# A change to a kernel

A Trainium2 kernel in raw Bass. Each change is traced through the code before it is run; then its result is given, and at the end why.

## The inputs

From the reference program:

~~~python
D_MODEL = 1024
BATCH = 1
SEQ = 512
DEPTH = 1
CHUNK = 64
A_HEADS = D_MODEL // 128
A_HEAD_DIM = 64
A_LEFT_CHUNKS = 8
A_BAND = A_LEFT_CHUNKS + 1
A_MAX_REL = 128
B_HEADS = D_MODEL // 128
B_Q_LORA = D_MODEL // 4
B_KV_LORA = D_MODEL // 8
B_NOPE = 64
B_ROPE = 32
B_V_DIM = 64
B_QK_DIM = B_NOPE + B_ROPE
ROPE_THETA = 10000.0
Q_BLOCK = 128
A_WIDTH = A_HEADS * A_HEAD_DIM
B_WIDTH = B_HEADS * B_V_DIM
D_MIX = A_WIDTH + B_WIDTH
IN_COLS = 3 * A_WIDTH + B_Q_LORA + B_KV_LORA + B_ROPE
D_FF = ((8 * D_MODEL // 3 + 127) // 128) * 128
EPS = 1e-6
NEG_INF = -1e30
CONV_WIDTH = D_MODEL // 2
RWKV_WIDTH = D_MODEL - CONV_WIDTH
RWKV_HEAD = 64
RWKV_HEADS = RWKV_WIDTH // RWKV_HEAD
CONV_K = 31
DECAY_LORA = 64
A_LORA = 64
GATE_LORA = 160
D_FF_2 = 2816
FFN_CONV_K = 3
N_RWKV_IN = 3 * RWKV_WIDTH + DECAY_LORA + A_LORA + GATE_LORA
N_IN = 2 * CONV_WIDTH + N_RWKV_IN
RMS_EPS = 1e-6
LN_EPS = 1e-5
LNX_EPS = 64e-5
_drawn_inputs = setup_inputs
def setup_inputs(seed=0):
    out = dict(first_inputs(seed))
    for name, value in second_inputs(seed + 1).items():
        if name != "x":
            out[name + "_2"] = value
    return out
def setup_inputs(seed=0):
    import zlib
    import numpy as np
    out = dict(_drawn_inputs(seed))
    spreads = {}
    factors = {'mix_norm': 4.59,
     'a_q_norm': 8.0,
     'a_k_norm': 8.0,
     'b_q_lat_norm': 8.0,
     'b_kv_lat_norm': 7.97,
     'b_q_nope_norm': 8.0,
     'b_q_rope_norm': 8.0,
     'b_k_nope_norm': 8.0,
     'b_k_rope_norm': 8.0,
     'ffn2_norm': 2.696,
     'mix_pre_g_2': 2.737,
     'mix_post_g_2': 3.769,
     'conv_dw_b_2': 7.093,
     'conv_ln_g_2': 15.96,
     'conv_ln_b_2': 37.096,
     'w2_2': 5.873,
     'k_k_2': 39.82,
     'k_a_2': 3.992,
     'lnx_g_2': 18.68,
     'lnx_b_2': 50.85,
     'ffn_pre_g_2': 2.869,
     'ffn_post_g_2': 4.144,
     'ffn_dw_b_2': 7.506}
    for name, (base, spread) in spreads.items():
        noise = np.random.default_rng([zlib.crc32(name.encode()), seed]).standard_normal(out[name].shape)
        drawn = base * np.exp(spread * noise) if base else spread * noise
        out[name] = __import__('jax').numpy.asarray(drawn.astype(out[name].dtype))
    for name, factor in factors.items():
        out[name] = (out[name] * factor).astype(out[name].dtype)
    return out
~~~

## The kernel

This version passes the check below. Parts that the changes do not touch are left out, as marked.

~~~python
from contextlib import ExitStack
import numpy as np
import concourse.bass as bass
from concourse import mybir
P = 128
T = 512
NT = T // P
D = 1024
KD = D // P
DFF = 2816
KF = DFF // P
CH = 64
# ... lines 13 to 16 left out
CONV_K = 31
# ... lines 18 to 25 left out
SLABS = [("gu1", 2 * KF), ("down1", 24), ("in1", 16), ("uq", 2), ("ukv", 1), ("out1", 8),
         ("gu2", 2 * KF), ("down2", 24), ("in2", 23), ("out2", 8), ("up", 2 * KF), ("down3", 24)]
def starts(items):
    at, n = {}, 0
    for name, count in items:
        at[name] = n
        n += count
    return at, n
SLAB_AT, N_SLABS = starts(SLABS)
# ... lines 35 to 42 left out
VEC_AT, N_VEC = starts(VEC_COLS)
# ... lines 44 to 47 left out
BOTH_AT, N_BOTH = starts(BOTH_COLS)
BLOCK1_AT, N_BLOCK1 = starts(BLOCK1_COLS)
BLOCK2_AT, N_BLOCK2 = starts(BLOCK2_COLS)
# ... lines 51 to 56 stand in the diff
def recurrence_plan():
    plan, made, unit = {}, 0, 0
    order = [(0, step) for step in RK_STEPS[:-1]] + [(1, RK_STEPS[0]), (0, RK_STEPS[-1])] + [(1, step) for step in RK_STEPS[1:]]
# ... lines 60 to 102 left out
def build(nc, x_in, slabs, ada_in, vec_in, both_in, block1_in, block2_in, rope_in, relb_in, lora_in, g2b_in,
          y_out):
    ctx = ExitStack()
    with ctx:
# ... lines 107 to 120 left out
        vec_t, both_t = place("vec", N_VEC), place("both", N_BOTH)
# ... lines 122 to 129 left out
        xT, h_hi, h_lo = tiles(xT_t, KD), tiles(hi_t, KD), tiles(lo_t, KD)
        w_raw, w_hi, w_lo = (tiles(t, RING, SLAB) for t in (wraw_t, whi_t, wlo_t))
        tmp = tiles(tmp_t, 6)
        act_hi, act_lo = tiles(acth_t, KF), tiles(actl_t, KF)
        def slot(name, at, n, dt=F32, w=T):
# ... lines 135 to 141 left out
        rope, vb, relb = tmp[:, 0:2, :], slot("vb", 34, 4), slot("relb", 38, 2)
        adaw = slot("adaw", 40, 2, w=SLAB)
        probT = slot("probT", 23, 8)
        prob = slot("prob", 31, 3)
# ... lines 146 to 165 left out
        bank = [bank_pair[i // 2][:, T * (i % 2):T * (i % 2) + T] for i in range(8)]
        def vec(k, j=0, n=1):
            return vec_t[:, VEC_AT[k] + j:VEC_AT[k] + j + n]
# ... lines 169 to 178 left out
        n_std, n_rs = small_t[:, 0:4], small_t[:, 4:8]
        both_ms, both_std, both_rs2, both_rs = (small_t[:, 8 + 4 * i:12 + 4 * i] for i in range(4))
        silc, mod_product = tmp_t[:, 2 * T:4 * T], tmp_t[:, 4 * T:6 * T]
        hd_rs = {"lat": small_t[:, 16:28], "main": small_t[:, 28:92], "up": small_t[:, 92:188]}
        gain_q = small_t[:, 200:203]
        row_max, row_nmax, row_sum = small_t[:, 188:192], small_t[:, 192:196], small_t[:, 196:200]
        d_end, omka = small_t[:, 216:232], small_t[:, 232:236]
        sems = {}
        def S(name):
            if name not in sems:
                sems[name] = ctx.enter_context(nc.semaphore(name))
            return sems[name]
# ... lines 191 to 200 left out
        def spread_bank(r):
            return 7 if r >= 11 else 6 if r % 2 == 0 else 4
        def rows(m, g=slice(None)):
# ... lines 204 to 222 stand in the diff
            with sp.Fori(1, N_LOADS // RING) as i:
                for r in range(RING):
                    sp.wait_ge(S("w_split"), i * RING + (r + 1 - RING))
                    sp.dma_start(w_raw[:, r, :], slabs[i * RING + r]).then_inc(S(f"w_raw_in{r}"), 16)
            for j in range(KD):
                sp.wait_ge(S("norm_lo"), 8 * NORMS.index("ffnpost") + j + 1)
                sp.dma_start(y_out[:, j, :], xT[:, j, :]).then_inc(S("y_out"), 16)
            sp.wait_ge(S("y_out"), 16 * KD)
        @block.gpsimd
        def _(pool):
            def split(n, r, loads, first=False):
                pool.wait_ge(S(f"w_raw_in{r}"), loads)
                if not first:
                    pool.wait_ge(S("slab_done"), n + (1 - RING))
# ... lines 237 to 239 left out
                nc.gpsimd.tensor_tensor(w_lo[:, r, :], w_raw[:, r, :], w_hi[:, r, :], ALU.subtract).then_inc(S("w_split"), 1)
# ... lines 241 to 246 left out
        def _(pe):
# ... lines 248 to 252 left out
            def product(out, n, r, act_h, act_l, ks=range(KD), first=0, start=True, stop=True, wait_k=None, at_slab=0):
                pe.wait_ge(S("w_split"), n + 1)
                for i, k in enumerate(ks):
                    if wait_k is not None:
                        wait_k(k)
                    w = slice(P * (at_slab + i), P * (at_slab + i) + P)
                    hi, lo = w_hi[:, r, w], w_lo[:, r, w]
# ... lines 260 to 267 stand in the diff
                            pe.wait_ge(S("w_split"), at + n + 1)
                        if n == 0:
                            wait_k(k)
                        w, r = slice(P * k, P * k + P), (at + n) % RING
# ... lines 272 to 277 stand in the diff
                mm(out, act_h[:, k, tok], w_lo[:, r, w], start=False, stop=False, skip_group_check=True)
                return mm(out, act_l[:, k, tok], w_hi[:, r, w], start=False, stop=stop, skip_group_check=True)
            def stat(out, square, mask, start, width):
                for t in range(NT):
# ... lines 282 to 284 left out
            def spread(out, cols, heads):
                w = P // heads
                for t in range(NT):
# ... lines 288 to 295 left out
            def norm_stats(name):
                if name == "ffnpre":
                    for j in range(KD):
                        pe.wait_ge(S("pre_square"), j + 1)
                        stat(bank[7], tmp[:, j % 4, :], const("ones"), j == 0, 1).then_inc(S("pre_stat"), 1)
                    return
                q = SUMMED.index(name)
                pe.wait_ge(S("norm_acc"), 6 * q + 6)
                stat(bank[7], tmp[:, 4, :], const("ones"), True, 1).then_inc(S("norm_stat"), 1)
                pe.wait_ge(S("norm_square"), 8 * q + 8)
                stat(bank[7], tmp[:, 1, :], const("ones"), False, 1).then_inc(S("norm_stat"), 1)
            def gained_stats():
                pe.wait_ge(S("gained_acc"), 6)
                stat(bank[4], tmp[:, 5, :], const("ones"), True, 1).then_inc(S("gained_stat"), 1)
                pe.wait_ge(S("gained_square"), 8)
                stat(bank[4], tmp[:, 3, :], const("ones"), False, 1).then_inc(S("gained_stat"), 1)
            def norm_spread(name):
                q = NORMS.index(name)
                pe.wait_ge(S("norm_rs"), q + 1)
                spread(bank[6], n_rs, 1).then_inc(S("norm_spread"), 1)
            def after_norm(name):
                q = NORMS.index(name)
                return lambda k: pe.wait_ge(S("norm_lo"), 8 * q + k + 1)
            def gate_up(name, o, norm):
                at = SLAB_AT[name]
                def pair(i, u):
                    pe.wait_ge(S("ff_product"), i * 2 + (o + u + 1))
# ... lines 323 to 329 stand in the diff
                    pair(i, 1)
            def down(name, o, done, done_at, norm):
                at = SLAB_AT[name]
                for m in range(KD):
                    if m >= 4:
                        pe.wait_ge(S(done), done_at + m - 3)
                    elif name == "down3":
                        pe.wait_ge(S("taps"), 2 * KF + m + 1)
                    else:
                        pe.wait_ge(S("ff_product"), o + KF + m // 2 + 1)
                    for s, (k0, k1) in enumerate(DOWN_CUT):
                        n = at + 3 * m + s
# ... lines 342 to 347 stand in the diff
                    pe.wait_ge(S("both_rs"), 1)
                    spread(bank[6], both_rs, 1).then_inc(S("both_spread"), 1)
                    pe.wait_ge(S("norm_rs"), NORMS.index(norm) + 1)
                    spread(bank[5], n_rs, 1).then_inc(S("norm_spread"), 1)
# ... lines 352 to 364 stand in the diff
            def head_spread(cols, heads):
# ... lines 366 to 382 stand in the diff
                    product(bank[m % 4], at + m, (at + m) % RING, h_hi, h_lo).then_inc(S("slab_done"), 1)
                elif m >= 12:
                    pe.wait_ge(S("w_split"), at + m + 1)
                    for k in (2 * (m - 12), 2 * (m - 12) + 1):
                        for t in range(NT):
                            if k == 0:
                                pe.wait_ge(S("in1_raw"), 9 + t)
                            last = turned_passes(bank[t], h_hi, h_lo, k, t, (at + m) % RING, k % 2, k == 0, k == KD - 1)
# ... lines 391 to 394 left out
                    last.then_inc(S("slab_done"), 1)
# ... lines 396 to 403 left out
            for t in range(14):
# ... lines 405 to 417 left out
                pe.wait_ge(S("in1_raw"), 16 + t - 3)
# ... lines 419 to 449 left out
            def scores(s):
                h, q = divmod(s, NT)
                e, j, out = h % 2, (h % 8) // 2, bank[s % 3]
                L, e64 = P * (q + 1), slice(CH * e, CH * e + CH)
                if s == 0:
                    pe.wait_ge(S("hd_applied"), 11)
                    pe.wait_ge(S("in1_raw"), 30)
# ... lines 457 to 461 left out
                if h < 8:
                    mm(out[:, 0:L], qa[e64, j, qs], ka[e64, j, 0:L], start=True, stop=True).then_inc(S("scores"), 1)
                    return
                e32 = slice(32 * (h % 4), 32 * (h % 4) + 32)
                mm(out[:, 0:L], qn[e64, j, qs], kn[e64, j, 0:L], start=True, stop=False, skip_group_check=True)
                mm(out[:, 0:L], qr[e32, (h - 8) // 4, qs], kr[e32, 0, 0:L], start=False, stop=False,
                   skip_group_check=True, tile_position=(32 * (h % 4), 0))
                e1 = slice(32 * (h % 4), 32 * (h % 4) + 1)
# ... lines 470 to 476 stand in the diff
                    last = nc.tensor.transpose(bank[3 + s % 2][:, P * kt:P * kt + P], prob[:, s % 3, P * kt:P * kt + P], ident)
                last.then_inc(S("turned"), 1)
            def values(h):
                pe.wait_ge(S("probT"), NT * h + NT)
                if h % 2 == 0 and h >= 4:
                    pe.wait_ge(S("o_lo"), h // 2 - 1)
                v = va if h < 8 else vb
                for kt in range(NT):
                    last = mm(bank[5 + (h // 2) % 2][CH * (h % 2):CH * (h % 2) + CH, P * kt:T],
                              v[:, kt, CH * (h % 8):CH * (h % 8) + CH], probT[:, NT * (h % 2) + kt, P * kt:T],
                              start=kt == 0, stop=kt == NT - 1, skip_group_check=True)
                last.then_inc(S("values"), 1)
            scores(0)
            for s in range(16 * NT + 2):
                if s + 1 < 16 * NT:
                    scores(s + 1)
                if s >= 2:
                    turn(s - 2)
                    if s % 2 and s <= 27:
                        late_norm((s - 3) // 2)
# ... lines 497 to 513 stand in the diff
            def project(m):
                if m >= 4:
                    pe.wait_ge(S("in2_raw"), m - 3 if m <= 18 else 16 + (m - 19) // 2)
                product(bank[m % 4], at + m, (at + m) % RING, h_hi, h_lo).then_inc(S("slab_done"), 1)
# ... lines 518 to 591 left out
            def recurrence(half):
# ... lines 593 to 661 left out
                for c in range(1, NC - 1):
                    for g in range(2):
# ... lines 664 to 670 left out
                        src = mHD if c == 1 else mS
# ... lines 672 to 733 left out
            for m in range(NT):
                product(bank[m], at + m, (at + m) % RING, h_hi, h_lo, ks=range(4, 8), start=False, at_slab=4,
                        wait_k=(lambda k: pe.wait_ge(S("mix_split"), k + 1)) if m == 0 else None)\
                    .then_inc(S("slab_done"), 1)
            for m in range(4, KD):
                pe.wait_ge(S("mid_a"), m - 3)
                product(bank[m % 4], at + m, (at + m) % RING, h_hi, h_lo).then_inc(S("slab_done"), 1)
# ... lines 741 to 745 left out
            def up_pair(i, u):
                for m in range(2):
                    n = 2 * u + m
                    pe.wait_ge(S("taps"), i * 4 + (n + 1))
                    product(bank[n], i * 4 + (at + n), (at + n) % RING, h_hi, h_lo).then_inc(S("slab_done"), 1)
            first_two(at, after_norm("ffnpre"), lambda n: pe.wait_ge(S("taps"), n + 1))
# ... lines 752 to 757 left out
        def _(act):
            f = nc.scalar.activation
            def norm_squares(name, src, wait=None):
                if name == "ffnpre":
                    for j in range(KD):
# ... lines 763 to 765 left out
                        f(tmp[:, j % 4, :], src[:, j, :], ACT.Square).then_inc(S("pre_square"), 1)
                    act.wait_ge(S("pre_stat"), 8)
                    f(n_std, bank[7][:, 0:4], ACT.Sqrt, bias=EPS, scale=1.0 / D).then_inc(S("norm_std"), 1)
                    return
                q = SUMMED.index(name)
# ... lines 771 to 776 stand in the diff
                    if name == "mixpre":
                        if j >= 3:
                            act.wait_ge(S("gained_acc"), j - 2)
                        f(tmp[:, 2 + j % 2 if j else 5, :], src[:, j, :], ACT.Square, scale=vec("final_norm", j))\
                            .then_inc(S("gained_square"), 1)
                act.wait_ge(S("norm_stat"), 2 * q + 2)
                f(n_std, bank[7][:, 0:4], ACT.Sqrt, bias=EPS, scale=1.0 / D).then_inc(S("norm_std"), 1)
# ... lines 784 to 792 stand in the diff
                        f(h_hi[:, j, :], tmp[:, 4 + j % 2, :], ACT.Copy).then_inc(S("norm_hi"), 1)
            def gate_up(name, o):
# ... lines 795 to 814 stand in the diff
                if a + 2 < 48:
                    act.wait_ge(S("ada_sum"), a + 1)
                    act.dma_start(adaw[:, a % 2, :], ada_in[a + 2]).then_inc(S(f"ada_in{a % 2}"), 16)
# ... lines 818 to 821 left out
            for i, name in enumerate(IN1_RAW + LATENT_RAW):
                act.wait_ge(S("in1_raw"), i + 1 if i < 12 else i + 5)
                if i >= 2:
                    act.wait_ge(S("hd_stat"), i - 1)
                f(tmp[:, i % 2, :], raw[name], ACT.Square).then_inc(S("hd_square"), 1)
                if i < 12:
                    next_modulation(i)
                if i == 3:
                    act.wait_ge(S("hd_stat"), 4)
                    f(hd_rs["lat"][:, 0:4], bank[7][:, 0:4], ACT.Sqrt, bias=EPS, scale=1.0 / 256).then_inc(S("hd_std"), 1)
                    f(hd_rs["lat"][:, 4:8], bank[7][:, 4:8], ACT.Sqrt, bias=EPS, scale=1.0 / 128).then_inc(S("hd_std"), 1)
                    f(hd_rs["lat"][:, 8:12], bank[7][:, 8:12], ACT.Sqrt, bias=EPS, scale=1.0 / 32).then_inc(S("hd_std"), 1)
                if i == 11:
                    act.wait_ge(S("hd_stat"), 12)
                    f(hd_rs["main"], bank[5][:, 0:64], ACT.Sqrt, bias=EPS, scale=1.0 / 64).then_inc(S("hd_std"), 1)
                    for a in range(12, 16):
                        next_modulation(a)
                if i == 21:
                    act.wait_ge(S("hd_stat"), 22)
                    up = hd_rs["up"]
                    f(up[:, 0:32], bank[7][:, 0:32], ACT.Sqrt, bias=EPS, scale=1.0 / 64).then_inc(S("hd_std"), 1)
                    f(up[:, 32:64], bank[7][:, 32:64], ACT.Sqrt, bias=EPS, scale=1.0 / 32).then_inc(S("hd_std"), 1)
                    f(up[:, 64:96], bank[7][:, 64:96], ACT.Sqrt, bias=EPS, scale=1.0 / 64).then_inc(S("hd_std"), 1)
                    act.dma_start(rope, rope_in).then_inc(S("rope_in"), 16)
            def softmax(s):
                h, q = divmod(s, NT)
                L = P * (q + 1)
                act.wait_ge(S("row_nmax"), s + 1)
# ... lines 850 to 856 stand in the diff
            def keep_turned(s):
                h, q = divmod(s, NT)
# ... lines 859 to 861 left out
                n = NT * (h % 2)
                f(probT[:, n:n + q + 1, P * q:P * q + P],
                  bank[3 + s % 2][:, 0:P * (q + 1)].rearrange("p (k c) -> p k c", c=P), ACT.Copy).then_inc(S("probT"), 1)
# ... lines 865 to 879 stand in the diff
                    if q == 3 and h < 6:
                        act.wait_ge(S("row_nmax"), NT * (h + 1))
# ... lines 882 to 886 left out
            out_hi(7)
            norm_squares("ffn2", xT, lambda j: act.wait_ge(S("x_new"), 8 + j + 1))
            act.wait_ge(S("slab_done"), SLAB_AT["gu2"])
            act.dma_start(block2_t[:, :], block2_in).then_inc(S("block2_in"), 16)
            act.dma_start(g2b[0:32, :], g2b_in).then_inc(S("lora_in"), 16)
            norm_hi("ffn2")
            gate_up("gu2", KF)
            norm_squares("mixpre", xT, lambda j: act.wait_ge(S("x_new"), 16 + j + 1))
            for i in range(2):
                act.dma_start(lora[:, i, :], lora_in[:, i, :]).then_inc(S("lora_in"), 16)
            norm_hi("mixpre")
            def raw_in(m):
                act.wait_ge(S("slab_done"), SLAB_AT["in2"] + m + 1)
# ... lines 900 to 903 left out
                f(shift[:, m % 2, 4:516], bank[m % 4][:, :], ACT.Copy).then_inc(S("in2_raw"), 1)
            def move(name, dst, g, half, scale=1.0):
                act.wait_ge(S("rk_mm"), RK_PLAN[half, name, g][0])
                f(rows(dst, g), made_at(half, name, g), ACT.Copy, scale=scale).then_inc(S("rk_" + name), 1)
            def inverse_root(first, eps, scale, ln, done):
                for g in range(2):
                    f(bank[6 + g][:, :], bank[6 + g][:, :], ACT.Ln, bias=eps, scale=scale).then_inc(S(ln), 1)
                for g in range(2):
                    act.wait_ge(S(ln), first + g + 1)
                    f(bank[6 + g][:, :], bank[6 + g][:, :], ACT.Exp, scale=-0.5).then_inc(S(done), 1)
            def lora_outs(n0, n1):
                for n in range(n0, n1):
                    G, i, b = LORA[n]
                    act.wait_ge(S("lora_mm"), n + 1)
                    if i < 2:
                        dst, bias = (rk_w, rk_a)[i][:, G % 2, :], vec(("w0", "a0")[i], G)
                        f(dst, bank[b], ACT.Sigmoid, bias=bias).then_inc(S("lora_out"), 1)
                    else:
                        f(gate[G], bank[b], ACT.Copy).then_inc(S("lora_out"), 1)
            def key_squares(half):
                for g in range(2):
                    act.wait_ge(S("rk_kk"), 2 * half + g + 1)
                    f(tmp[:, g, :], key_at[half][:, g, :], ACT.Square).then_inc(S("rk_ksq"), 1)
# ... lines 927 to 1021 left out
            with act.Fori(0, KF // 2) as i:
                for u in range(2):
                    act.wait_ge(S("up_product"), i * 2 + (u + 1))
                    for m in range(2):
# ... lines 1026 to 1029 left out
                        f(tmp[:, n, :], bank[n][:, :], ACT.Identity, bias=b, scale=w2).then_inc(S("tap2"), 1)
                    act.wait_ge(S("taps"), i * 4 + (4 + 2 * u + 1))
                    f(tmp[:, 2 * u, :], tmp[:, 2 * u, :], ACT.Silu).then_inc(S("up_silu"), 1)
            norm_squares("ffnpost", mid_h, lambda j: act.wait_ge(S("mid_h"), j + 1))
        @block.vector
        def _(dve):
# ... lines 1036 to 1041 left out
            def sum_squares(name, j):
# ... lines 1043 to 1048 left out
                v.tensor_tensor(tmp[:, 4, :], tmp[:, 4, :], tmp[:, j % 2, :], ALU.add).then_inc(S("norm_acc"), 1)
                if name == "mixpre":
# ... lines 1051 to 1053 left out
                    v.tensor_tensor(tmp[:, 5, :], tmp[:, 5, :], tmp[:, 2 + j % 2, :], ALU.add).then_inc(S("gained_acc"), 1)
            def norm_rs(name):
                q = NORMS.index(name)
                dve.wait_ge(S("norm_std"), q + 1)
                v.reciprocal(n_rs, n_std).then_inc(S("norm_rs"), 1)
                if name == "mixpre":
                    dve.wait_ge(S("norm_rs"), q + 1)
                    link(v.tensor_tensor(both_ms, n_rs, n_rs, ALU.mult))
                    dve.wait_ge(S("gained_stat"), 2)
                    v.tensor_tensor(both_ms, both_ms, bank[4][:, 0:4], ALU.mult).then_inc(S("both_ms"), 1)
                    dve.wait_ge(S("both_std"), 1)
                    link(v.reciprocal(both_rs2, both_std))
                    v.tensor_tensor(both_rs, both_rs2, n_rs, ALU.mult).then_inc(S("both_rs"), 1)
# ... lines 1067 to 1072 stand in the diff
                    dve.wait_ge(S("norm_hi"), 8 * HI_AT[name] + j + 1)
                    t = tmp[:, 4 + j % 2, :]
                    if name in shf:
                        v.scalar_tensor_tensor(out=h_lo[:, j, :], in0=t, scalar=shf[name][:, j:j + 1], in1=h_hi[:, j, :],
                                               op0=ALU.add, op1=ALU.subtract).then_inc(S("norm_lo"), 1)
                    else:
                        v.tensor_tensor(h_lo[:, j, :], t, h_hi[:, j, :], ALU.subtract).then_inc(S("norm_lo"), 1)
                for j in range(KD):
                    if j >= 2:
                        lo(j - 2)
                        dve.wait_ge(S("norm_lo"), 8 * NORMS.index(name) + j - 1)
                    v.scalar_tensor_tensor(out=tmp[:, 4 + j % 2, :], in0=xT[:, j, :], scalar=gain[:, j:j + 1], in1=bank[6][:, :],
                                           op0=ALU.mult, op1=ALU.mult).then_inc(S("norm_t"), 1)
                lo(KD - 2)
                lo(KD - 1)
            def norm_add(name, src):
                norm_rs(name)
                for j in range(KD):
                    v.scalar_tensor_tensor(out=src[:, j, :], in0=src[:, j, :], scalar=gp[name][:, j:j + 1], in1=bank[6][:, :],
                                           op0=ALU.mult, op1=ALU.mult).then_inc(S("norm_t"), 1)
                    dve.wait_ge(S("norm_t"), 8 * SCALED_AT[name] + j + 1)
                    v.tensor_tensor(xT[:, j, :], xT[:, j, :], src[:, j, :], ALU.add).then_inc(S("norm_lo"), 1)
            def hidden(i, u, o, product):
                t = tmp[:, 4 + u, :]
                at = i * 2 + u
                dve.wait_ge(S(product), i * 2 + ((o if product == "ff_product" else 0) + u + 3))
                hi = acth_t[:, bass.ds(at * T, T)]
                v.tensor_copy(hi, t).then_inc(S("act_hi"), 1)
# ... lines 1101 to 1111 stand in the diff
                for m in range(KD):
                    sum_squares(norm, m - 1)
# ... lines 1114 to 1130 stand in the diff
                dve.wait_ge(S(f"ada_in{a % 2}"), 16 * (a // 2 + 1))
                if a == 0:
                    dve.wait_ge(S("silu_c"), 1)
                else:
                    dve.wait_ge(S("ada_sum"), a)
                v.tensor_tensor_reduce(out=mod_product, in0=adaw[:, a % 2, :], in1=silc, scale=1.0, scalar=0.0,
                                       op0=ALU.mult, op1=ALU.add, accum_out=mod[:, a:a + 1]).then_inc(S("ada_sum"), 1)
            applied = [0]
            def apply(dst, gain, scale=None):
# ... lines 1140 to 1145 left out
            def split_latent(src, hi, lo):
                link(v.tensor_copy(hi, src))
                v.tensor_tensor(lo, src, hi, ALU.subtract).then_inc(S("cq_split"), 1)
            dest = [cq[:, 0, :], cq[:, 1, :], ckv[:, 0, :], kr[:, 0, :]] + [qa[:, j, :] for j in range(4)] + \
                   [ka[:, j, :] for j in range(4)] + [va[:, t, :] for t in range(NT)]
            link(v.tensor_scalar(gain_q[:, 0:1], vec("a_q_norm"), 64.0 ** -0.5, None, ALU.mult))
            link(v.tensor_scalar(gain_q[:, 1:2], vec("b_q_nope_norm"), 96.0 ** -0.5, None, ALU.mult))
            link(v.tensor_scalar(gain_q[:, 2:3], vec("b_q_rope_norm"), 96.0 ** -0.5, None, ALU.mult))
            for m in range(16):
                if m == 12:
                    modulation(11)
                    dve.wait_ge(S("hd_std"), 4)
                    v.reciprocal(hd_rs["main"], hd_rs["main"]).then_inc(S("hd_rs"), 1)
                    for j in range(4):
                        apply(qa[:, j, :], gain_q[:, 0:1]).then_inc(S("hd_applied"), 1)
                        modulation(12 + j)
# ... lines 1162 to 1168 stand in the diff
                    dve.wait_ge(S("hd_std"), 3)
                    v.reciprocal(hd_rs["lat"], hd_rs["lat"]).then_inc(S("hd_rs"), 1)
                if m == 6:
                    dve.wait_ge(S("hd_spread"), 1)
                    link(v.scalar_tensor_tensor(out=cq[:, 0, :], in0=cq[:, 0, :], scalar=vec("b_q_lat_norm", 0),
                                                in1=bank[6][:, :], op0=ALU.mult, op1=ALU.mult))
                    apply(cq[:, 1, :], vec("b_q_lat_norm", 1)).then_inc(S("hd_applied"), 1)
# ... lines 1176 to 1178 left out
                    apply(ckv[:, 0, :], vec("b_kv_lat_norm")).then_inc(S("hd_applied"), 1)
                    dve.wait_ge(S("hd_applied"), 2)
                    split_latent(ckv[:, 0, :], ckv_hi[:, 0, :], ckv_lo[:, 0, :])
                if m == 8:
                    apply(kr[:, 0, :], vec("b_k_rope_norm")).then_inc(S("hd_applied"), 1)
# ... lines 1184 to 1186 left out
            for t in range(14):
                if t in (2, 5, 13):
                    dve.wait_ge(S("slab_done"), SLAB_AT["uq"] + (2, 5, 13).index(t) + 1)
# ... lines 1190 to 1192 left out
                v.tensor_copy(raw2[t], bank[t % 4][:, :]).then_inc(S("in1_raw"), 1)
                if 1 <= t < 3:
                    apply(ka[:, t + 1, :], vec("a_k_norm")).then_inc(S("hd_applied"), 1)
            dve.wait_ge(S("hd_std"), 7)
            v.reciprocal(hd_rs["up"], hd_rs["up"]).then_inc(S("hd_rs"), 1)
            def late_norm(j):
                if j < 10:
                    if j < 4:
                        dst, gain = qn[:, j, :], gain_q[:, 1:2]
                    elif j < 6:
                        dst, gain = qr[:, j - 4, :], gain_q[:, 2:3]
                    else:
                        dst, gain = kn[:, j - 6, :], vec("b_k_nope_norm")
                    apply(dst, gain).then_inc(S("hd_applied"), 1)
# ... lines 1207 to 1215 left out
                v.tensor_tensor(m, m, tmp[:, 4, :], ALU.add).then_inc(S("roped"), 1)
                dve.wait_ge(S("roped"), k + 1)
            def score_max(s):
                h, q = divmod(s, NT)
                L, c = P * (q + 1), s % 4
# ... lines 1221 to 1223 left out
                if h < 8:
# ... lines 1225 to 1228 left out
                    link(v.tensor_tensor_reduce(out=prob[:, s % 3, 0:L], in0=bank[s % 3][:, 0:L],
                                                in1=relb[:, h % 2, T - L:T], scale=1.0, scalar=LOWEST,
                                                op0=ALU.add, op1=ALU.max, accum_out=row_max[:, c:c + 1]))
                    v.tensor_scalar(row_nmax[:, c:c + 1], row_max[:, c:c + 1], -1.0, None, ALU.mult).then_inc(S("row_nmax"), 1)
                else:
                    v.tensor_reduce(row_nmax[:, c:c + 1], bank[s % 3][:, 0:L], AXX, ALU.max, negate=True)\
                        .then_inc(S("row_nmax"), 1)
# ... lines 1236 to 1247 stand in the diff
            for s in range(16 * NT + 3):
                if s < 16 * NT:
                    score_max(s)
                if 1 <= s <= 16 * NT:
                    normalise(s - 1)
# ... lines 1253 to 1256 left out
                if s >= 3:
                    h, q = divmod(s - 3, NT)
# ... lines 1259 to 1262 left out
            link(v.tensor_tensor(mod, mod, vec("ada_b", 0, 48), ALU.add))
            v.scalar_tensor_tensor(out=gs["mixpre"], in0=mod[:, 8:16], scalar=1.0, in1=vec("mix_pre_g", 0, 8),
                                   op0=ALU.add, op1=ALU.mult).then_inc(S("gain_made"), 1)
            dve.wait_ge(S("gain_made"), 1)
            v.tensor_tensor(gs["mixpre"], gs["mixpre"], vec("final_norm", 0, 8), ALU.mult)
            v.scalar_tensor_tensor(out=gs["ffnpre"], in0=mod[:, 32:40], scalar=1.0, in1=vec("ffn_pre_g", 0, 8),
                                   op0=ALU.add, op1=ALU.mult)
# ... lines 1270 to 1276 stand in the diff
            norm_split("mixpre", gs["mixpre"])
            v.memset(tmp_t[:, 2 * T:2 * T + 4], 0.0)
            v.memset(tmp_t[:, 2 * T + 516:2 * T + 520], 0.0).then_inc(S("shift_zero"), 1)
            link(v.tensor_scalar(omka, vec("k_a", 0, 4), -1.0, 1.0, ALU.mult, ALU.add))
            def shifted(m, dst, rows_=slice(0, P)):
                raw = shift[:, m % 2, :]
                dve.wait_ge(S("in2_raw"), m + 1)
                link(v.tensor_tensor(dst, raw[rows_, 3:515], raw[rows_, 4:516], ALU.subtract))
                v.scalar_tensor_tensor(out=dst, in0=dst, scalar=vec("mu", m)[rows_, :], in1=raw[rows_, 4:516],
# ... lines 1286 to 1297 left out
            def prepare(half, g):
                G = 2 * half + g
# ... lines 1300 to 1302 left out
                v.tensor_tensor(mO2[:, g, :], mO1[:, g, :], rk_w[:, g, :], ALU.subtract).then_inc(S("rk_cum"), 1)
# ... lines 1304 to 1315 left out
            def bonus(half, g):
                G = 2 * half + g
# ... lines 1318 to 1320 left out
            def convolve(n):
                for k, j in taps[:n]:
                    w, src = vec("conv_w", CONV_K * j + k), conv_in[:, j, 2 + k:2 + k + T]
# ... lines 1324 to 1417 left out
            def out(half):
                r_ = of_half(rk_r, half)
                for g in range(2):
                    G = 2 * half + g
# ... lines 1422 to 1458 left out
            def mix_split(j):
                src = conv_out[:, j, :] if j < 4 else rk_r[:, j - 4, :]
# ... lines 1461 to 1591 left out
~~~

## The check

Each version is built for the chip and then run in the instruction-level simulator with its race detector on. The run must end, and the outputs must be finite and agree with the reference within bounds. A version can fail by a data race, a semaphore race, a deadlock, NaN or inf, wrong values, a read of memory that it has not written, or a refusal by the build. The simulator fills memory that was never written with NaN and refuses most reads of bytes that still belong to an earlier tile.

## Change 1, to the kernel above

~~~diff
--- before.py
+++ after.py
@@ -51,6 +51,7 @@
 HI_AT = {"ffn1": 0, "mix": 1, "ffn2": 2, "mixpre": 3, "ffnpre": 4}
 SCALED_AT = {"ffn1": 0, "mix": 1, "ffn2": 2, "mixpre": 3, "mixpost": 4, "ffnpre": 5, "ffnpost": 6}
 NORMS = ["ffn1", "mix", "ffn2", "mixpre", "mixpost", "ffnpre", "ffnpost"]
+LATE = ["ffn1", "mix", "ffn2"]
 SUMMED = [n for n in NORMS if n != "ffnpre"]
 RK_STEPS = ["tv", "tk tb tq", "ar+p0 mr+mt", "q0", "q1 p1", "x", "p2+r1", "q2", "r2 q3", "r3", "rt1 y1", "r4",
             "rt2 y2", "r5", "w+z", "g+rho", "hd", "y", "d"]
@@ -204,19 +205,13 @@
             return m[:, g, :].rearrange("p (c t) -> p c t", c=NC)
         def every_chunk(t64):
             return t64.unsqueeze(1).to_broadcast([P, NC, CH])
-        def wait_normed(engine, s):
-            if s < 8 * NT:
-                engine.wait_ge(S("a_normed"), s + 1)
-            else:
-                engine.wait_ge(S("b_normed"), s - 8 * NT + 1)
         block = ctx.enter_context(nc.Block())
         @block.sync
         def _(sp):
+            for dst, src in ((both_t, both_in), (vec_t, vec_in)):
+                sp.dma_start(dst[:, :], src).then_inc(S("tables_in"), 16)
             for h in range(2):
                 sp.dma_start(xT[:, 4 * h:4 * h + 4, :], x_in[:, 4 * h:4 * h + 4, :]).then_inc(S(f"x_in{h}"), 16)
-                if h == 0:
-                    for dst, src in ((both_t, both_in), (vec_t, vec_in)):
-                        sp.dma_start(dst[:, :], src).then_inc(S("tables_in"), 16)
             for r in range(RING):
                 sp.dma_start(w_raw[:, r, :], slabs[r]).then_inc(S(f"w_raw_in{r}"), 16)
             sp.dma_start(block1_t[:, :], block1_in).then_inc(S("block1_in"), 16)
@@ -260,8 +255,10 @@
                     a, b = start and i == 0, stop and i == len(ks) - 1
                     last = passes(out, hi, lo, act_h[:, first + k, :], act_l[:, first + k, :], a, b)
                 return last
-            def first_two(at, wait_k, wait_bank):
+            def first_two(at, wait_k, wait_bank, late=None):
                 for k in range(KD):
+                    if late and k == 5:
+                        norm_stats(late)
                     for n in range(2):
                         if k == 0:
                             wait_bank(n)
@@ -272,6 +269,8 @@
                         last = passes(bank[n], w_hi[:, r, w], w_lo[:, r, w], h_hi[:, k, :], h_lo[:, k, :], k == 0, k == KD - 1)
                         if k == KD - 1:
                             last.then_inc(S("slab_done"), 1)
+                if late:
+                    norm_spread(late)
             def turned_passes(out, act_h, act_l, k, t, r, half, start, stop):
                 tok, w = slice(P * t, P * t + P), slice(T * half, T * half + T)
                 mm(out, act_h[:, k, tok], w_hi[:, r, w], start=start, stop=False, skip_group_check=True)
@@ -323,7 +322,7 @@
                     for m in range(2):
                         n = 2 * u + m
                         product(bank[n], i * 4 + (at + n), (at + n) % RING, h_hi, h_lo).then_inc(S("slab_done"), 1)
-                first_two(at, after_norm(norm), lambda n: pe.wait_ge(S("ff_product"), o + 1))
+                first_two(at, after_norm(norm), lambda n: pe.wait_ge(S("ff_product"), o + 1), norm)
                 pair(0, 1)
                 with pe.Fori(1, KF // 2) as i:
                     pair(i, 0)
@@ -342,6 +341,8 @@
                         wait_k = (lambda k: pe.wait_ge(S("act_lo"), o + 3 + k)) if m == 0 else None
                         product(bank[m % 4], n, n % RING, act_hi, act_lo, ks=range(k0, k1), start=s == 0, stop=s == 2,
                                 wait_k=wait_k).then_inc(S("slab_done"), 1)
+                if norm in LATE:
+                    return
                 norm_stats(norm)
                 if norm == "mixpre":
                     gained_stats()
@@ -352,13 +353,13 @@
                 else:
                     norm_spread(norm)
             pe.wait_ge(S("tables_in"), 32)
-            norm_stats("ffn1")
-            norm_spread("ffn1")
             gate_up("gu1", 0, "ffn1")
             down("down1", 0, "x_new", 0, "mix")
             raw_n, spread_n = [0], [0]
             def head_stat(name, bk, col, mask, width, start):
                 pe.wait_ge(S("hd_square"), raw_n[0] + 1)
+                if raw_n[0] == 0:
+                    pe.wait_ge(S("norm_std"), 2)
                 stat(bank[bk][:, col:col + NT * width], tmp[:, raw_n[0] % 2, :], const(mask)[:, 0:width], start, width)\
                     .then_inc(S("hd_stat"), 1)
                 raw_n[0] += 1
@@ -366,17 +367,18 @@
                 r = spread_n[0]
                 if r >= 2:
                     pe.wait_ge(S("hd_applied"), r - 1 if r < 12 else r)
+                if r == 0:
+                    pe.wait_ge(S("rs_copied"), 2)
                 spread(bank[spread_bank(r)], cols, heads).then_inc(S("hd_spread"), 1)
                 spread_n[0] += 1
             at = SLAB_AT["in1"]
             stats_in1 = [("cq0", 7, 0, "ones", 1, True), ("cq1", 7, 0, "ones", 1, False), ("ckv0", 7, 4, "ones", 1, False),
                          ("kr0", 7, 8, "quarter", 1, False)] + \
                         [(IN1_RAW[4 + j], 5, 8 * j, "head2", 2, j == 0) for j in range(8)]
-            pe.wait_ge(S("norm_std"), 2)
             pe.wait_ge(S("block1_in"), 16)
             for m in range(16):
                 if m == 0:
-                    first_two(at, after_norm("mix"), lambda n: pe.wait_ge(S("x_new"), 5 + n))
+                    first_two(at, after_norm("mix"), lambda n: pe.wait_ge(S("x_new"), 5 + n), "mix")
                 elif 2 <= m < 12:
                     if m >= 4:
                         pe.wait_ge(S("in1_raw"), m - 3)
@@ -470,7 +472,7 @@
                 mm(out[:, L - CH:L], const("maskq")[e1, :], const("maskk")[e1, :], start=False, stop=True,
                    skip_group_check=True, tile_position=(32 * (h % 4), 0)).then_inc(S("scores"), 1)
             def turn(s):
-                wait_normed(pe, s)
+                pe.wait_ge(S("probs_normed"), s + 1)
                 if s >= 2:
                     pe.wait_ge(S("probT"), s - 1)
                 for kt in range(s % NT + 1):
@@ -497,17 +499,15 @@
                     if (s - 2) % NT == 0 and s > 2:
                         values((s - 2) // NT - 1)
             values(15)
-            def short(name, done, done_at, wait_k, norm):
+            def short(name, done, done_at, wait_k):
                 at = SLAB_AT[name]
                 for m in range(KD):
                     if m >= 4:
                         pe.wait_ge(S(done), done_at + m - 3)
                     product(bank[m % 4], at + m, (at + m) % RING, h_hi, h_lo, wait_k=wait_k if m == 0 else None)\
                         .then_inc(S("slab_done"), 1)
-                norm_stats(norm)
-                norm_spread(norm)
             pe.wait_ge(S("probT"), 16 * NT)
-            short("out1", "x_new", 8, lambda k: pe.wait_ge(S("o_lo"), k + 1), "ffn2")
+            short("out1", "x_new", 8, lambda k: pe.wait_ge(S("o_lo"), k + 1))
             gate_up("gu2", KF, "ffn2")
             down("down2", KF, "x_new", 16, "mixpre")
             at = SLAB_AT["in2"]
@@ -771,6 +771,8 @@
                 for j in range(KD):
                     if wait is not None:
                         wait(j)
+                    if j and name in ("ffn1", "mix"):
+                        norm_hi(name, j - 1)
                     if j >= 3:
                         act.wait_ge(S("norm_acc"), 6 * q + j - 2)
                     f(tmp[:, j % 2 if j else 4, :], src[:, j, :], ACT.Square).then_inc(S("norm_square"), 1)
@@ -784,9 +786,12 @@
                 if name == "mixpre":
                     act.wait_ge(S("both_ms"), 1)
                     f(both_std, both_ms, ACT.Sqrt, bias=EPS, scale=1.0 / D).then_inc(S("both_std"), 1)
-            def norm_hi(name):
-                for j in range(KD):
+            def norm_hi(name, only=None):
+                for j in range(KD) if only is None else (only,):
                     act.wait_ge(S("norm_t"), 8 * SCALED_AT[name] + j + 1)
+                    if name in LATE:
+                        f(h_hi[:, j, :], tmp[:, 2 + j % 2, :], ACT.Copy).then_inc(S("norm_hi"), 1)
+                        continue
                     if name in shf:
                         f(h_hi[:, j, :], tmp[:, 4 + j % 2, :], ACT.Identity, bias=shf[name][:, j:j + 1]).then_inc(S("norm_hi"), 1)
                     else:
@@ -795,20 +800,20 @@
                 at = SLAB_AT[name]
                 with act.Fori(0, KF // 2) as i:
                     for u in range(2):
-                        act.wait_ge(S("slab_done"), i * 4 + (at + 2 * u + 2))
-                        act.wait_ge(S("ff_product"), i * 2 + (o + u + 1))
-                        f(tmp[:, 2 + u, :], bank[2 * u][:, :], ACT.Silu).then_inc(S("silu"), 1)
+                        act.wait_ge(S("gate_scaled"), i * 2 + (o + u + 1))
+                        f(tmp[:, 2 + u, :], tmp[:, 2 + u, :], ACT.Silu).then_inc(S("silu"), 1)
             norm_squares("ffn1", xT, lambda j: act.wait_ge(S(f"x_in{j // 4}"), 16) if j % 4 == 0 else None)
-            norm_hi("ffn1")
+            norm_hi("ffn1", KD - 1)
             gate_up("gu1", 0)
             norm_squares("mix", xT, lambda j: act.wait_ge(S("x_new"), j + 1))
+            norm_hi("mix", KD - 1)
             act.wait_ge(S("slab_done"), SLAB_AT["in1"])
             for h in range(2):
                 act.dma_start(relb[:, h, :], relb_in[h]).then_inc(S(f"relb_in{h}"), 16)
-            act.dma_start(silc, ada_in[48]).then_inc(S("c_in"), 16)
             for a in range(2):
                 act.dma_start(adaw[:, a, :], ada_in[a]).then_inc(S(f"ada_in{a}"), 16)
-            norm_hi("mix")
+            act.wait_ge(S("norm_lo"), 16)
+            act.dma_start(silc, ada_in[48]).then_inc(S("c_in"), 16)
             act.wait_ge(S("c_in"), 16)
             f(silc, silc, ACT.Silu).then_inc(S("silu_c"), 1)
             def next_modulation(a):
@@ -850,7 +855,7 @@
                 if s >= 3:
                     act.wait_ge(S("turned"), s - 2)
                 if s >= 4:
-                    wait_normed(act, s - 4)
+                    act.wait_ge(S("probs_normed"), s - 3)
                 src = prob[:, s % 3, 0:L] if h < 8 else bank[s % 3][:, 0:L]
                 f(prob[:, s % 3, 0:L], src, ACT.Exp, bias=row_nmax[:, s % 4:s % 4 + 1],
                   accum_out=row_sum[:, s % 4:s % 4 + 1]).then_inc(S("probs"), 1)
@@ -865,15 +870,9 @@
             def out_hi(p):
                 act.wait_ge(S("values"), 2 * p + 2)
                 f(h_hi[:, p, :], bank[5 + p % 2][:, :], ACT.Copy).then_inc(S("o_hi"), 1)
-            def normalise(s):
-                L, c = P * (s % NT + 1), s % 4
-                act.wait_ge(S("row_rs"), s + 1)
-                f(prob[:, s % 3, 0:L], prob[:, s % 3, 0:L], ACT.Copy, scale=row_sum[:, c:c + 1]).then_inc(S("a_normed"), 1)
             for s in range(16 * NT + 2):
                 if s < 16 * NT:
                     softmax(s)
-                if 1 <= s <= 8 * NT:
-                    normalise(s - 1)
                 if s >= 2:
                     keep_turned(s - 2)
                     h, q = divmod(s - 2, NT)
@@ -1067,6 +1066,24 @@
                     dve.wait_ge(S("both_spread"), 1)
                     return
                 dve.wait_ge(S("norm_spread"), q + 1)
+            def gained(name, gain, j):
+                at = 8 * NORMS.index(name)
+                if j >= 2:
+                    dve.wait_ge(S("norm_lo"), at + j - 1)
+                elif name == "ffn2":
+                    dve.wait_ge(S("x_new"), 16)
+                if name != "ffn1":
+                    dve.wait_ge(S("x_new"), 8 * LATE.index(name) + j if name == "ffn2" else j + 1)
+                v.tensor_scalar(tmp[:, 2 + j % 2, :], xT[:, j, :], gain[:, j:j + 1], None, ALU.mult).then_inc(S("norm_t"), 1)
+            def late_rs(name, dst):
+                norm_rs(name)
+                v.tensor_copy(dst, bank[6]).then_inc(S("rs_copied"), 1)
+                dve.wait_ge(S("rs_copied"), LATE.index(name) + 1)
+            def gained_lo(name, j):
+                if j < 0:
+                    return
+                dve.wait_ge(S("norm_hi"), 8 * HI_AT[name] + j + 1)
+                v.tensor_tensor(h_lo[:, j, :], tmp[:, 2 + j % 2, :], h_hi[:, j, :], ALU.subtract).then_inc(S("norm_lo"), 1)
             def norm_split(name, gain):
                 norm_rs(name)
                 def lo(j):
@@ -1101,11 +1118,17 @@
                 dve.wait_ge(S("act_hi"), i * 2 + (o + u + 1))
                 v.tensor_tensor(actl_t[:, bass.ds(at * T, T)], t, hi, ALU.subtract).then_inc(S("act_lo"), 1)
             def gate_up(name, o):
+                at = SLAB_AT[name]
                 with dve.Fori(0, KF // 2) as i:
                     for u in range(2):
+                        dve.wait_ge(S("slab_done"), i * 4 + (at + 2 * u + 2))
+                        dve.wait_ge(S("ff_product"), i * 2 + (o + u + 1))
+                        v.tensor_tensor(tmp[:, 2 + u, :], bank[2 * u], tmp[:, 0, :], ALU.mult).then_inc(S("gate_scaled"), 1)
+                        dve.wait_ge(S("act_lo"), i * 2 + (o + u + 1))
+                        v.tensor_tensor(tmp[:, 4 + u, :], bank[2 * u + 1], tmp[:, 0, :], ALU.mult).then_inc(S("up_scaled"), 1)
+                        dve.wait_ge(S("up_scaled"), i * 2 + (o + u + 1))
                         dve.wait_ge(S("silu"), i * 2 + (o + u + 1))
-                        dve.wait_ge(S("act_lo"), i * 2 + (o + u + 1))
-                        v.tensor_tensor(tmp[:, 4 + u, :], tmp[:, 2 + u, :], bank[2 * u + 1][:, :], ALU.mult)\
+                        v.tensor_tensor(tmp[:, 4 + u, :], tmp[:, 2 + u, :], tmp[:, 4 + u, :], ALU.mult)\
                             .then_inc(S("ff_product"), 1)
                         hidden(i, u, o, "ff_product")
             def add_half(o, at, n_slabs, scale, norm):
@@ -1114,17 +1137,27 @@
                     dve.wait_ge(S("slab_done"), at + n_slabs * (m + 1))
                     v.scalar_tensor_tensor(out=xT[:, m, :], in0=bank[m % 4][:, :], scalar=scale, in1=xT[:, m, :],
                                            op0=ALU.mult, op1=ALU.add).then_inc(S("x_new"), 1)
+                    if norm == "mix":
+                        gained(norm, vec("mix_norm", 0, 8), m)
+                        gained_lo(norm, m - 1)
             for name, n in (("ff_product", 2), ("act_lo", 2), ("taps", 4), ("up_product", 2)):
                 for _ in range(n):
                     v.memset(small_t[:, 255:256], 0.0).then_inc(S(name), 1)
                     dve.wait_ge(S(name), _ + 1)
+            dve.wait_ge(S("tables_in"), 32)
             for j in range(KD):
+                if j % 4 == 0:
+                    dve.wait_ge(S(f"x_in{j // 4}"), 16)
+                gained("ffn1", vec("ffn1_norm", 0, 8), j)
                 sum_squares("ffn1", j)
-            dve.wait_ge(S("tables_in"), 32)
-            norm_split("ffn1", vec("ffn1_norm", 0, 8))
+                gained_lo("ffn1", j - 1)
+            gained_lo("ffn1", KD - 1)
+            late_rs("ffn1", tmp[:, 0, :])
             gate_up("gu1", 0)
             add_half(0, SLAB_AT["down1"], 3, 0.5, "mix")
-            norm_split("mix", vec("mix_norm", 0, 8))
+            gained_lo("mix", KD - 1)
+            rs_copy = vb[:, 0, :]
+            late_rs("mix", rs_copy)
             modulated = [0]
             def modulation(a):
                 modulated[0] = a + 1
@@ -1162,7 +1195,10 @@
                     for j in range(2):
                         apply(ka[:, j, :], vec("a_k_norm")).then_inc(S("hd_applied"), 1)
                 dve.wait_ge(S("slab_done"), SLAB_AT["in1"] + (m + 1 if m < 12 else 16))
-                v.tensor_copy(dest[m], bank[m % 4][:, :]).then_inc(S("in1_raw"), 1)
+                if m < 12:
+                    v.tensor_tensor(dest[m], bank[m % 4], rs_copy, ALU.mult).then_inc(S("in1_raw"), 1)
+                else:
+                    v.tensor_scalar(dest[m], bank[m % 4], n_rs[:, m - 12:m - 11], None, ALU.mult).then_inc(S("in1_raw"), 1)
                 if 1 <= m < 12:
                     modulation(m - 1)
                 if m == 5:
@@ -1236,12 +1272,9 @@
             def normalise(s):
                 L, c = P * (s % NT + 1), s % 4
                 dve.wait_ge(S("probs"), s + 1)
-                if s < 8 * NT:
-                    v.reciprocal(row_sum[:, c:c + 1], row_sum[:, c:c + 1]).then_inc(S("row_rs"), 1)
-                    return
                 link(v.reciprocal(row_sum[:, c:c + 1], row_sum[:, c:c + 1]))
                 v.tensor_scalar(prob[:, s % 3, 0:L], prob[:, s % 3, 0:L], row_sum[:, c:c + 1], None, ALU.mult)\
-                    .then_inc(S("b_normed"), 1)
+                    .then_inc(S("probs_normed"), 1)
             def out_lo(p):
                 dve.wait_ge(S("o_hi"), p + 1)
                 v.tensor_tensor(h_lo[:, p, :], bank[5 + p % 2][:, :], h_hi[:, p, :], ALU.subtract).then_inc(S("o_lo"), 1)
@@ -1270,7 +1303,11 @@
             v.tensor_tensor(gp["mixpost"], mod[:, 16:24], vec("mix_post_g", 0, 8), ALU.mult)
             v.tensor_tensor(gp["ffnpost"], mod[:, 40:48], vec("ffn_post_g", 0, 8), ALU.mult).then_inc(S("mod_ready"), 1)
             add_half(8, SLAB_AT["out1"], 1, 1.0, "ffn2")
-            norm_split("ffn2", vec("ffn2_norm", 0, 8))
+            for j in range(KD):
+                gained("ffn2", vec("ffn2_norm", 0, 8), j)
+                gained_lo("ffn2", j - 1)
+            gained_lo("ffn2", KD - 1)
+            late_rs("ffn2", tmp[:, 0, :])
             gate_up("gu2", KF)
             add_half(16, SLAB_AT["down2"], 3, 0.5, "mixpre")
             dve.wait_ge(S("block2_in"), 16)
~~~

### Trace

1. The hunks, in order.
- `LATE` is a new name list.
- `wait_normed` goes. The table DMAs move ahead of the `x_in` DMAs.
- `first_two` gains `late`: `norm_stats` at k = 5 (bank 7) and `norm_spread` (bank 6) after the last k.
- `gate_up`, `down`, the `in1` prologue and `short` on PE drop their own statistics. `head_stat` and `head_spread` gain first-trip waits on `norm_std` and `rs_copied`.
- `turn` and `softmax` wait on `probs_normed`.
- ACT interleaves `norm_hi(name, j - 1)` with the squares, reading `tmp[:, 2 + j % 2]`. Its SiLU runs in place on `tmp[:, 2 + u]`. The `silc` DMA moves later, and ACT's `normalise` goes.
- DVE gains `gained`, `late_rs` and `gained_lo`. Its `gate_up` scales banks 2u and 2u+1 by `tmp[:, 0]`. `add_half`, the ffn1 prologue, the `in1` copies, `normalise` and the ffn2 block change.

2. Moved loads. `tables_in` reaches 32 after two DMAs, and DVE waits 32 before `vec("ffn1_norm")`. PE waits 32 before `gate_up`. For x, `gained` at j = 0 and 4 follows `x_in0` and `x_in1`. All three reads have a wait for the full count.

3. ffn1 by hand. DVE j = 0: `gained` writes tmp 2, norm_t 1. ACT: square 0 into tmp 4, then `norm_hi(0)` needs norm_t 1, then square 1. DVE j = 1: tmp 3, norm_t 2; `gained_lo(0)` needs norm_hi 1, giving norm_lo 1. DVE j = 2: `gained` waits norm_lo 0 + 2 - 1 = 1 before reusing tmp 2. Middle, j = 5: waits norm_lo 4, and `gained_lo(3)` ran at j = 4. ACT's square 7 waits norm_acc 5. The body of `sum_squares` is partly left out, but `norm_acc` 6 per norm fits sums of j = 1 to 6.

4. Could PE at k = 5 block the chain it waits on? It has needed only norm_lo 1 to 5. `norm_stats` then needs norm_acc 6 and norm_square 8, which ACT and DVE reach without PE. ACT's wait for norm_stat 2 and its `norm_hi(7)` come after that, then `gained_lo(7)` gives norm_lo 8, so k = 7 proceeds. `norm_spread` needs norm_rs 1, from `late_rs`, whose own next wait is norm_spread. The chain has no cycle.

5. `gate_up`. With `ff_product` and `act_lo` started at 2, trip i = 0, u = 0 of gu1 needs slab_done at + 2, ff_product 1, act_lo 1. Trip i = 5, u = 1 needs ff_product 12: 2 initial plus 10 products through index 9, whose read of tmp 3 must be over. Last trip i = 10, u = 1 needs 22. `gate_scaled`, `up_scaled` and `silu` count 22 per layer, matching KF = 22 and o = KF in gu2. PE refills banks 2u and 2u+1 after `ff_product`, and that product waits `up_scaled` and `silu`, so both PSUM reads have ended. Each tensor_tensor has at most one PSUM input, as the Trainium skill's PSUM page allows.

6. `tmp[:, 0]` as the spread copy: its last reader, the sum of square 6, is counted in norm_acc 6, which PE awaits before the statistics that lead to the copy. `late_rs` waits `rs_copied`, closing the read-after-write on DVE.

7. mix. In `add_half`, m = 2 runs `sum_squares(1)`, then x_new 3, then `gained` with `S("x_new"), ... j + 1` = 3 and norm_lo 9. `gained_lo(1)` needs norm_hi 10, which ACT gives at j = 2 after x_new 3. At m = 7 x_new is 8 and the wait is 8. These counts fit down1.

8. in1 scaling. For m < 12 the output has tokens on the free axis, and `rs_copy` is the spread. For m >= 12 `turned_passes` puts tokens on partitions, and `n_rs[:, m - 12:m - 11]` is the column for token tile t. `n_rs` is next rewritten at ffn2. `rs_copy` sits in `vb[:, 0, :]`, written after the down1 slabs were waited for. The layout inside `slot` is left out, so its exact bytes stay unchecked.

9. Softmax. One counter `probs_normed` runs to 64 on DVE. `turn` waits s + 1; `softmax` at s >= 4 waits s - 3, i.e. the normalise of s - 4. The removed ACT `normalise` carried `row_rs`, which now has neither setter nor waiter in the printed lines. PE's `scores` starts a new bank under waits partly left out.

10. ffn2. `add_half(8, SLAB_AT["out1"], 1, 1.0, "ffn2")` runs first. Which value does `x_new` have afterwards? Its increments are in `add_half`, one per m: 8 in the down1 call, 8 in the out1 call, total 16. The memset loop that presets counters names `ff_product`, `act_lo`, `taps` and `up_product`, not `x_new`. ACT agrees: ffn2 squares wait `8 + j + 1`, at most 16, and mixpre squares wait `16 + j + 1`.

11. Then `gained("ffn2", ..., j)` executes `dve.wait_ge(S("x_new"), 8 * LATE.index(name) + j if name == "ffn2" else j + 1)`. `LATE.index("ffn2")` is 2. Python reads the argument as `(16 + j) if name == "ffn2" else (j + 1)`. At j = 0: 16, met. At j = 1: first the `elif` wait of 16, met, then 17. Could something raise 16 to 17? The next increments come from `add_half(16, SLAB_AT["down2"], ...)`, which DVE reaches only after this loop and `gate_up("gu2", KF)`. DVE waits for its own later instruction.

12. Could an unseen increment raise it? Were `x_new` already above 16 there, ACT's mixpre wait for 17 would pass before down2's first result, which would contradict the meaning of the unchanged lines. PE's `down("down2", KF, "x_new", 16, ...)` waits 16 + m - 3 for bank reuse and gives the same base.

13. Consequence: DVE stops at j = 1 having run `gained` for j = 0 and `gained_lo(-1)`. norm_t stops at 17, norm_lo at 16. PE in gu2's `first_two` stops at norm_lo 17; ACT finishes no ffn2 sum, since norm_acc 13 onwards never comes. The run cannot end.

14. Weighing: the ffn1, mix, gate and softmax rewrites trace through, with no value or race fault found before this point. The wait for 17 against a ceiling of 16 is met on every schedule, so the expected result is a hang in the ffn2 norm.

Verdict before the run: it deadlocks (chance of passing: 3 in 100).

### Result

The version deadlocked.

~~~text
DeadlockException: Deadlock detected!
simulate(): machine quiescent with 14 timeline(s) still parked — deadlock:
  Core 0: DVE waits for an instruction of its own.
  The program has branches, so an instruction said to be still to come may never run.
  Core 0: DVE is stuck at I-9863 (TensorScalarPtr, kernel.py:1077): x_new (Sem120) is 16 and must be >= 17. DVE I-9969 (TensorScalarPtr, kernel.py:1138) would add 1, but comes 49 instructions after this wait, on the same engine; 7 more instructions would add to it.
  Core 0: ACT is stuck at I-8154 (Activation, kernel.py:785): norm_stat (Sem115) is 4 and must be >= 6. PE I-2717 (Matmult, kernel.py:281) would add 1, but comes 34 instructions after I-2677, where PE is stuck; 7 more instructions would add to it.
  Core 0: SP is stuck at I-11106 (FusedRegOps, just before kernel.py:221): w_split (Sem108) is 99 and must be 
~~~

## Trying a fix

Step 11 holds for DVE at I-9863: x_new is 16, must be 17. ACT's line, read with the code, shows a second cycle. ACT waits for norm_stat 6 with 4 present, after its ffn2 squares. Those statistics now sit in first_two at k = 5, behind norm_lo 17 to 21. Each norm_lo needs norm_hi, but norm_hi("ffn2") follows norm_squares, whose last wait is that norm_stat; only ffn1 and mix interleave. SP's line is cut. One repair is to supply an x_new wait of 16 and the ffn2 norm_hi before the norm_stat wait. Interleaving them with the squares would not do: add_half awaits squares, while gained for ffn2 comes after add_half, since out1 reads h_hi. All eight therefore go between the last square and that wait.

~~~diff
--- before.py
+++ after.py
@@ -782,4 +782,6 @@
                         f(tmp[:, 2 + j % 2 if j else 5, :], src[:, j, :], ACT.Square, scale=vec("final_norm", j))\
                             .then_inc(S("gained_square"), 1)
+                if name == "ffn2":
+                    norm_hi(name)
                 act.wait_ge(S("norm_stat"), 2 * q + 2)
                 f(n_std, bank[7][:, 0:4], ACT.Sqrt, bias=EPS, scale=1.0 / D).then_inc(S("norm_std"), 1)
@@ -889,5 +891,4 @@
             act.dma_start(block2_t[:, :], block2_in).then_inc(S("block2_in"), 16)
             act.dma_start(g2b[0:32, :], g2b_in).then_inc(S("lora_in"), 16)
-            norm_hi("ffn2")
             gate_up("gu2", KF)
             norm_squares("mixpre", xT, lambda j: act.wait_ge(S("x_new"), 16 + j + 1))
@@ -1074,5 +1075,5 @@
                     dve.wait_ge(S("x_new"), 16)
                 if name != "ffn1":
-                    dve.wait_ge(S("x_new"), 8 * LATE.index(name) + j if name == "ffn2" else j + 1)
+                    dve.wait_ge(S("x_new"), 16 if name == "ffn2" else j + 1)
                 v.tensor_scalar(tmp[:, 2 + j % 2, :], xT[:, j, :], gain[:, j:j + 1], None, ALU.mult).then_inc(S("norm_t"), 1)
             def late_rs(name, dst):
~~~

DVE passes x_new 16 and gives norm_t 17 to 24; ACT answers with norm_hi 17 to 24, so PE reaches k = 5, where norm_acc 18 and norm_square 24 are already due. norm_stat 6, norm_std 3, norm_rs 3 and norm_spread 3 follow. The x_new 16 gate keeps h_hi intact until out1 ends. Counts are unchanged. The risk is a fault beyond this norm, in the rewritten gu2 or in left-out lines, so passing is likely but not certain. Chance of passing: 85 in 100.

The patched version passed the check.

The run confirms that both waits are met and the outputs agree; it was not made on a chip. ACT still waits for `norm_stat` 6. The first message shows only that wait and that its setter stands behind PE's own stop; that it closes a cycle of its own is read from the code. No hunk was tested alone, so that either half is needed rests on the code. The patch cures the fault and keeps the late ffn2 statistics. It leaves a redundant `elif name == "ffn2"` wait for 16. It gives up issuing the `block2_t` and `g2b` DMAs ahead of ACT's ffn2 `norm_hi` copies.

## Why change 1 failed

Two rules bear on the case. The message reports the first fault directly; the second is read from the code. An engine cannot pass a wait whose missing increments stand behind it in its own stream. Nor can a ring of engines proceed when each waits for what the next issues only after its own wait: here ACT for PE's `norm_stat`, PE for DVE's `norm_lo`, and DVE, once past `x_new`, for ACT's `norm_hi`.

Before the change, `norm_split("ffn2", ...)` had no `x_new` wait in its printed lines, and `short` ran `norm_stats` ahead of `first_two`. A chip would hang too; the Trainium skill's hang page lists unsatisfiable semaphore waits as a cause.

The trace in hindsight. The trace's verdict was right, and steps 10 and 11 decided it.

Step 13 is false in "ACT finishes no ffn2 sum, since norm_acc 13 onwards never comes". The sums are DVE's, and `add_half` runs `sum_squares(norm, m - 1)` before each `x_new` add, so the full count of `x_new` puts `norm_acc` at 18. ACT had passed those waits and stood at `norm_stat`.

Step 14's weighing omitted the second cycle; step 4 tested that order for ffn1, where it makes no cycle, and no step repeated it for ffn2. The patched version does not have that cycle.

Step 12's doubt is settled by the message. Steps 3, 8 and 9 rested partly on left-out lines. Step 1 is wrong that `gate_up` and the `in1` prologue on PE drop their own statistics: the dropped ones stood before `gate_up("gu1", 0, "ffn1")`, in `down` for the `LATE` norms and in `short`, while the `in1` prologue lost only a `norm_std` wait and both now pass a `late` norm to `first_two`.

To carry over. When a helper's semaphore target is computed from a layer index plus a loop index, compare each of its values with the increments that can arrive before that wait is passed; where the waiting engine is the only setter, as here, those are the ones issued earlier in its own stream. When statistics move inside the product that consumes the normed data, recheck each norm's ACT order separately.
